# A change to a kernel

A Trainium2 kernel in Tile. Each change is traced through the code before it is run; then its result is given, and at the end why.

## The inputs

From the reference program:

~~~python
D_MODEL = 1024
BATCH = 1
SEQ = 1024
DEPTH = 1
EPS = 1e-6
CONV_WIDTH = 4
N_BRANCHES = 3
GMLP_WIDTH = D_MODEL
GMLP_GROUPS = 8
GMLP_GROUP_DIM = GMLP_WIDTH // GMLP_GROUPS
GMLP_CHUNK = 128
LRU_WIDTH = D_MODEL
LRU_HEADS = 8
LRU_HEAD_DIM = LRU_WIDTH // LRU_HEADS
LRU_C = 8.0
SSD_WIDTH = D_MODEL
SSD_HEAD_DIM = 64
SSD_HEADS = SSD_WIDTH // SSD_HEAD_DIM
SSD_GROUPS = 4
SSD_HEADS_PER_GROUP = SSD_HEADS // SSD_GROUPS
SSD_STATE = 128
SSD_CHUNK = 128
SSD_CONV_DIM = SSD_WIDTH + 2 * SSD_GROUPS * SSD_STATE
MLP_HIDDEN = 4 * D_MODEL
GMLP_IN = 2 * GMLP_WIDTH
LRU_IN = 2 * LRU_WIDTH
SSD_IN = SSD_WIDTH + SSD_CONV_DIM + SSD_HEADS
GATE_IN = N_BRANCHES * D_MODEL
D_IN = GMLP_IN + LRU_IN + SSD_IN + GATE_IN
SPLIT_POINTS = (GMLP_IN,
                GMLP_IN + LRU_IN,
                GMLP_IN + LRU_IN + SSD_WIDTH,
                GMLP_IN + LRU_IN + SSD_WIDTH + SSD_CONV_DIM,
                GMLP_IN + LRU_IN + SSD_IN)
~~~

The reference program's inputs, by name, type and shape:

~~~text
x: float32 [1, 1024, 1024]
norm_mix_g: float32 [1, 1024]
w_in: float32 [1, 1024, 10256]
b_gate: float32 [1, 3, 1024]
gmlp_ln_g: float32 [1, 1024]
gmlp_ln_b: float32 [1, 1024]
gmlp_w_s: float32 [1, 8, 128, 128]
gmlp_b_s: float32 [1, 8, 128]
lru_conv_w: float32 [1, 4, 1024]
lru_conv_b: float32 [1, 1024]
lru_w_r: float32 [1, 8, 128, 128]
lru_b_r: float32 [1, 1024]
lru_w_i: float32 [1, 8, 128, 128]
lru_b_i: float32 [1, 1024]
lru_lambda: float32 [1, 1024]
ssd_conv_w: float32 [1, 4, 2048]
ssd_conv_b: float32 [1, 2048]
ssd_dt_bias: float32 [1, 16]
ssd_a_log: float32 [1, 16]
ssd_d: float32 [1, 16]
ssd_norm_g: float32 [1, 1024]
w_branch_a: float32 [1, 1024, 1024]
w_branch_b: float32 [1, 1024, 1024]
w_branch_c: float32 [1, 1024, 1024]
w_out: float32 [1, 1024, 1024]
norm_mlp_g: float32 [1, 1024]
w_mlp_up: float32 [1, 1024, 4096]
w_mlp_down: float32 [1, 4096, 1024]
final_norm_g: float32 [1024]
~~~

## The kernel

This version passes the check below. Parts that the changes do not touch are left out, as marked.

~~~python
from contextlib import ExitStack
import concourse.bass as bass
import concourse.tile as tile
from concourse import mybir
from concourse._compat import with_exitstack
from concourse.masks import make_identity
F32 = mybir.dt.float32
F32R = mybir.dt.float32r
I32 = mybir.dt.int32
AF = mybir.ActivationFunctionType
ALU = mybir.AluOpType
ENG = mybir.EngineType
IN_ORDER = {ENG.PE, ENG.Activation}
P = 128
T = 1024
D = 1024
KD = D // P
NCH = T // P
HF = 512
EPS = 1e-6
GELU_C = 0.044715
GELU_S = 0.7978845608028654
C_U, C_V, C_XB, C_GATE, C_Z, C_XBC, C_DT, C_G = 0, 1024, 2048, 3072, 4096, 5120, 7168, 7184
VBLOCKS = ((678, 346, False), (0, 340, True), (340, 338, False))
SPACER = 40
WARM = 18
AHEAD = 2
@with_exitstack
def trunk_kernel(ctx: ExitStack, tc: tile.TileContext, x, norm_mix_g, w_in, b_gate, gmlp_ln_g, gmlp_ln_b,
# ... lines 30 to 36 left out
    base = ctx.enter_context(tc.tile_pool(name="base", bufs=1))
    wp = ctx.enter_context(tc.tile_pool(name="w", bufs=6))
    rawp = ctx.enter_context(tc.tile_pool(name="raw", bufs=2))
    small = ctx.enter_context(tc.tile_pool(name="small", bufs=1))
    auxp = ctx.enter_context(tc.tile_pool(name="auxps", bufs=4, space=bass.MemoryType.PSUM))
    wide = ExitStack()
    first = ExitStack()
    rowsp = first.enter_context(tc.tile_pool(name="rowsps", bufs=4, space=bass.MemoryType.PSUM))
    dram = ctx.enter_context(tc.tile_pool(name="scratch", bufs=1, space=bass.MemoryType.DRAM))
    normed = ExitStack()
    xp = normed.enter_context(tc.tile_pool(name="xn", bufs=16, side="right"))
    acts = ExitStack()
    pools = [acts.enter_context(tc.tile_pool(name="act", bufs=15))]
    mixers, vectors = ExitStack(), ExitStack()
    halfp = mixers.enter_context(tc.tile_pool(name="half", bufs=16))
    lrup = vectors.enter_context(tc.tile_pool(name="lruw", bufs=1))
    const = vectors.enter_context(tc.tile_pool(name="const", bufs=1))
    uid = [0]
    def nm(s):
        uid[0] += 1
        return f"{s}_{uid[0]}"
    def act(shape=(P, T), dt=F32):
        return pools[0].tile(list(shape), dt, tag="act", name=nm("a"))
    def half_(shape=(P, HF), dt=F32):
        return halfp.tile(list(shape), dt, tag="half", name=nm("h"))
    def aux():
        return auxp.tile([P, HF], F32, tag="aux", name=nm("aux"))
    def sm(n, tag, dt=F32, bufs=None):
        return small.tile([P, n], dt, tag=tag, name=nm(tag), bufs=bufs)
# ... lines 66 to 71 left out
    def hsl(h):
        return slice(h * HF, h * HF + HF)
    def v_load(bi, k2, pool):
        c0, n, has_dt = VBLOCKS[bi]
        raw = pool.tile([P, 2, HF], F32, tag="raw", name=nm("raw")) if pool else act((P, 2, HF))
        rsl = slice(k2 * 256, k2 * 256 + 256)
        nc.sync.dma_start(out=raw[:, :, :n], in_=w_in[rsl, C_V + c0:C_V + c0 + n].rearrange("(k p) e -> p k e", p=P))
        if has_dt:
            nc.sync.dma_start(out=raw[:, :, n:n + 16], in_=w_in[rsl, C_DT:C_DT + 16].rearrange("(k p) e -> p k e", p=P))
        return raw
    def rsqrt_col(dst, v, scale, e):
        nh, r, q = sm(1, "rsq_v", bufs=2), sm(1, "rsq_r", bufs=2), sm(1, "rsq_q", bufs=2)
        ts(out=r, in0=v, scalar1=scale, scalar2=e, op0=ALU.mult, op1=ALU.add)
        ts(out=nh, in0=r, scalar1=-0.5, scalar2=None, op0=ALU.mult)
        ts(out=r.bitcast(I32), in0=r.bitcast(I32), scalar1=-0.5, scalar2=float(0x5F3759DF), op0=ALU.mult, op1=ALU.add)
        for i in range(3):
            stt(out=q, in0=r, scalar=nh, in1=r, op0=ALU.mult, op1=ALU.mult)
            stt(out=(dst if i == 2 else r), in0=q, scalar=1.5, in1=r, op0=ALU.add, op1=ALU.mult)
    def rsqrt_cols(dst, v, scale, e):
        n = v.shape[-1]
        nh, r, q = (sm(4, f"rsqn_{i}")[:, :n] for i in "vrq")
        ts(out=r, in0=v, scalar1=scale, scalar2=e, op0=ALU.mult, op1=ALU.add)
        ts(out=nh, in0=r, scalar1=-0.5, scalar2=None, op0=ALU.mult)
        ts(out=r.bitcast(I32), in0=r.bitcast(I32), scalar1=-0.5, scalar2=float(0x5F3759DF), op0=ALU.mult, op1=ALU.add)
        gtt, gts = nc.gpsimd.tensor_tensor, nc.gpsimd.tensor_scalar
        for i in range(3):
            gtt(out=q, in0=r, in1=r, op=ALU.mult)
            gtt(out=q, in0=q, in1=nh, op=ALU.mult)
            gts(out=q, in0=q, scalar1=1.0, scalar2=1.5, op0=ALU.mult, op1=ALU.add)
            gtt(out=(dst if i == 2 else r), in0=q, in1=r, op=ALU.mult)
    def split(dst_hi, dst_lo, src, eng=None, cast=None):
        if cast:
            cast.tensor_copy(out=dst_hi, in_=src)
        else:
            actv(dst_hi, src, AF.Copy)
        (eng or nc.vector).tensor_tensor(out=dst_lo, in0=src, in1=dst_hi.bitcast(F32), op=ALU.subtract)
    class Pairs:
        def __init__(self, *new):
            self.t, self.new = {}, new
        def tile(self, part, half, kp):
            if (part, half, kp) not in self.t:
                self.t[part, half, kp] = self.new[half % len(self.new)]((P, 2, 4, P), F32R)
            return self.t[part, half, kp]
        def rhs(self, part, k, half):
            return self.tile(part, half, k // 2)[:, k % 2]
        def tok(self, part, k, c):
            return self.tile(part, c // 4, k // 2)[:, k % 2, c % 4]
    class Whole:
        def __init__(self, hi, lo):
            self.p = (hi, lo)
        def rhs(self, part, k, half):
            return self.p[part][k][:, hsl(half)]
    def transpose_rows(row):
        ps = [rowsp.tile([P, HF], F32, tag="rps", name=nm("rps")) for _ in range(2)]
        for k in range(KD):
            nc.tensor.transpose(out=ps[k // 4][:, k % 4 * P:(k % 4 + 1) * P], in_=row[:, k * P:(k + 1) * P], identity=ident)
        return ps
    def x_high(ps, c, q):
        for k in range(4 * q, 4 * q + 4):
            actv(X.tok(0, k, c), ps[q][:, k % 4 * P:(k % 4 + 1) * P], AF.Identity, scale=g2c[:, k:k + 1])
    def x_low(ps, c, q):
        for k in range(4 * q, 4 * q + 4):
            stt(out=X.tok(1, k, c), in0=ps[q][:, k % 4 * P:(k % 4 + 1) * P], scalar=g2c[:, k:k + 1],
                in1=X.tok(0, k, c).bitcast(F32), op0=ALU.mult, op1=ALU.subtract)
    def w_pair(in_w):
        if not in_w:
            return act((P, 2, HF), F32R), act((P, 2, HF), F32R)
        return [wp.tile([P, 2, HF], F32R, tag="w", name=nm("wb")) for _ in range(2)]
    def v_weights(bi, k2s=range(4), eng=None, cast=None):
# ... lines 141 to 143 left out
        for k2 in k2s:
# ... lines 145 to 149 left out
            else:
                for k in range(2):
                    hi, lo = half_(dt=F32R), half_(dt=F32R)
                    split(hi[:, :nt], lo[:, :nt], raw[:, k, :nt], eng, cast)
                    out_.append((hi[:, :nt], lo[:, :nt]))
        return out_
    X = Pairs(lambda shape, dt_: xp.tile(list(shape), dt_, tag="xn", name=nm("xn")))
    def load_rows(rws, parts):
        r = 0
        for a in parts:
            nc.sync.dma_start(out=rws[r:r + a.shape[0], :P], in_=a)
            r += a.shape[0]
    def columns(name, rws, n, pool=const):
        ps = aux()
        nc.tensor.transpose(out=ps[:, :n], in_=rws[:n, :P], identity=ident[:n, :n])
        cols = pool.tile([P, n], F32, name=name)
        nc.vector.tensor_copy(out=cols, in_=ps[:, :n])
        return cols
    def rows_of(a):
        return a.rearrange("(n p) -> n p", p=P)
# ... lines 170 to 185 left out
    def gelu2(dst, ps, w):
        sq = act()[:, :w]
        actv(sq, ps, AF.Square)
        stt(out=sq, in0=sq, scalar=1.0 / GELU_C, in1=ps, op0=ALU.add, op1=ALU.mult)
        actv(sq, sq, AF.Tanh, scale=GELU_S * GELU_C)
        stt(out=dst, in0=sq, scalar=1.0, in1=ps, op0=ALU.add, op1=ALU.mult)
    dtb = const.tile([P, 16], F32, name="dtb")
    al = const.tile([P, 16], F32, name="al")
    dtr = const.tile([P, NCH, 16], F32, name="dtr")
    dcol = const.tile([P, 8], F32, name="dcol")
    bs = const.tile([P, 8, P], F32, name="bs")
    wT = const.tile([P, 8, P], F32, name="wT")
    acs = const.tile([P, P], F32, name="acs")
    nacs = const.tile([P, P], F32, name="nacs")
    v2 = [None] * NCH
    v_raw = [[None] * 4 for _ in VBLOCKS]
    def v_matmuls(bi, wk, c, ps, ks):
        c0, n, has_dt = VBLOCKS[bi]
        nt = n + (16 if has_dt else 0)
        for k in ks:
            for i, (a, w) in enumerate(((0, 0), (0, 1), (1, 0))):
                mm(ps[:, :nt], X.tok(a, k, c), wk[k][w], start=(k == 0 and i == 0), stop=(k == KD - 1 and i == 2))
    def v_chunk(bi, wk, c):
        c0, n, has_dt = VBLOCKS[bi]
        nt = n + (16 if has_dt else 0)
        ps = aux()
        v_matmuls(bi, wk, c, ps, range(KD))
        gelu2(v2[c][:, c0:c0 + n], ps[:, :n], n)
        if has_dt:
            tt(out=dtr[:, c, :], in0=ps[:, n:nt], in1=dtb, op=ALU.add)
    def v_block(bi, wk):
        for c in range(NCH):
            v_chunk(bi, wk, c)
    def gelu_in(c):
        c0, n, _ = VBLOCKS[0]
        ps, sq = v_ps[c], act()[:, :n]
        actv(sq, ps[:, :n], AF.Square)
        stt(out=sq, in0=sq, scalar=1.0 / GELU_C, in1=ps[:, :n], op0=ALU.add, op1=ALU.mult)
        return sq
    def gelu_out(c, sq):
        c0, n, _ = VBLOCKS[0]
        actv(sq, sq, AF.Tanh, scale=GELU_S * GELU_C)
        stt(out=v2[c][:, c0:c0 + n], in0=sq, scalar=1.0, in1=v_ps[c][:, :n], op0=ALU.add, op1=ALU.mult)
    with tc.manual_schedule():
        rows, v_ps, xt = [], [None] * NCH, [None] * NCH
        def row_load(c):
            rows.append(act())
            nc.sync.dma_start(out=rows[c], in_=x[c * P:(c + 1) * P, :])
# ... lines 234 to 245 left out
        ident = base.tile([P, P], F32, name="ident")
        make_identity(nc, ident)
        ones = base.tile([P, P], F32, name="ones")
        nc.vector.memset(ones, 1.0)
        one_r = base.tile([P, P], F32R, name="one_r")
        tri = const.tile([P, P], F32, name="tri")
        nc.gpsimd.affine_select(out=tri, in_=ones, pattern=[[1, P]], compare_op=ALU.is_ge, fill=0.0,
                                base=0, channel_multiplier=-1)
        g2c = base.tile([P, 2 * KD], F32, name="g2c")
        eps_z = base.tile([P, 1], F32, name="eps_z")
# ... lines 256 to 258 left out
        def row_sum(c):
            actv(v2[NCH - 1], rows[c], AF.Square, accum_out=ss[:, c:c + 1])
        def row_root(a, b):
            (rsqrt_col if a in (0, 2) else rsqrt_cols)(rs[:, a:b], ss[:, a:b], 1.0 / D, EPS)
        def row_scale(c, pool=False):
            if pool:
                nc.gpsimd.tensor_scalar(out=rows[c], in0=rows[c], scalar1=rs[:, c:c + 1], scalar2=0.0, op0=ALU.mult, op1=ALU.add)
            else:
                ts(out=rows[c], in0=rows[c], scalar1=rs[:, c:c + 1], scalar2=None, op0=ALU.mult)
        def v_start(c, ks):
            if ks[0] == 0:
                v_ps[c] = aux()
            v_matmuls(0, wv0, c, v_ps[c], ks)
# ... lines 272 to 356 left out
    mainp = wide.enter_context(tc.tile_pool(name="mainps", bufs=2, space=bass.MemoryType.PSUM))
    va = columns("va", acs, P, base)
    BG, LNG, LNB, LCB, LBR, LBI, LAM, SNG, SCB, LCW = 0, 24, 32, 40, 48, 56, 64, 72, 80, 96
    ts(out=va[:, SNG:SNG + 8], in0=va[:, SNG:SNG + 8], scalar1=512 ** 0.5, scalar2=None, op0=ALU.mult)
    vb = columns("vb", nacs, 64)
    vh = base.tile([P, P], F32, name="vh")
    ts(out=vh, in0=va, scalar1=0.5, scalar2=None, op0=ALU.mult)
    scw = const.tile([P, 64], F32, name="scw")
    ts(out=scw, in0=vb, scalar1=0.5, scalar2=None, op0=ALU.mult)
    nlam = const.tile([P, 8], F32, name="nlam")
    ts(out=nlam, in0=va[:, LAM:LAM + 8], scalar1=-1.0, scalar2=None, op0=ALU.mult)
    spl = const.tile([P, 8], F32, name="spl")
    softplus(spl, nlam)
    s1 = const.tile([P, 8], F32, name="s1")
    ts(out=s1, in0=spl, scalar1=-2.0, scalar2=None, op0=ALU.mult)
    s2 = const.tile([P, 8], F32, name="s2")
    ts(out=s2, in0=spl, scalar1=-4.0, scalar2=None, op0=ALU.mult)
    def position_weights():
        wps = [mainp.tile([P, T], F32, tag="ps", name=nm("ps"))[:, hsl(0)] for _ in range(2)]
# ... lines 376 to 397 left out
    def w4(shape=(P, T), dt=F32):
        return wp.tile(list(shape), dt, tag="w", name=nm("wt"))
    def r4(shape=(P, T), dt=F32):
        return rawp.tile(list(shape), dt, tag="raw", name=nm("rt"))
    def seventh(ps, lhs, rhs, new):
        n = 0
        for kk in range(4):
            for l, r in ((0, 0), (0, 1), (1, 0)):
                mm(ps, lhs[l][kk], rhs[r][kk], start=(new and n == 0), stop=(n == 11), skip_group_check=not new)
                n += 1
    class Weights:
        def __init__(self, src, col, new):
            self.new = new
            self.a, self.b = r4((P, KD, P)), act((P, KD, P))
            for t, c0 in ((self.a, col), (self.b, col + P)):
                nc.sync.dma_start(out=t, in_=src[:, c0:c0 + P].rearrange("(k p) e -> p k e", p=P))
            self.op = {}
        def both(self, names, t):
            hi, lo = self.new((P, KD, P), F32R), self.new((P, KD, P), F32R)
            split(hi, lo, t)
            for i, n in enumerate(names):
                self.op[n] = [[p[:, 4 * i + kk, :] for kk in range(4)] for p in (hi, lo)]
        def cast1(self):
            self.both(("A11", "A12"), self.a)
        def sums1(self):
            self.s12, self.s34 = act((P, KD, P)), act((P, KD, P))
            tt(out=self.s12[:, 0:4], in0=self.b[:, 0:4], in1=self.b[:, 4:8], op=ALU.add)
            tt(out=self.s34[:, 0:4], in0=self.a[:, 0:4], in1=self.b[:, 0:4], op=sub)
        def sums2(self):
            tt(out=self.s12[:, 4:8], in0=self.s12[:, 0:4], in1=self.a[:, 0:4], op=sub)
            tt(out=self.s34[:, 4:8], in0=self.a[:, 4:8], in1=self.s12[:, 4:8], op=sub)
        def cast12(self):
            self.both(("S1", "S2"), self.s12)
        def cast34(self):
            self.both(("S3", "S4"), self.s34)
        def cast22(self):
            t = act((P, KD, P), F32R)
            split(t[:, 0:4], t[:, 4:8], self.b[:, 4:8])
            self.op["A22"] = [[t[:, 4 * p + kk, :] for kk in range(4)] for p in range(2)]
    def wtile(src):
        raw = rawp.tile([P, KD, P], F32, tag="raw", name=nm("raw"))
        nc.sync.dma_start(out=raw, in_=src.rearrange("(k p) e -> p k e", p=P))
        hi = wp.tile([P, KD, P], F32R, tag="w", name=nm("wh"))
        lo = wp.tile([P, KD, P], F32R, tag="w", name=nm("wl"))
        actv(hi, raw, AF.Copy)
        actv(lo, hi.bitcast(F32), AF.Copy, scale=-1.0)
        nc.gpsimd.dma_start(out=lo, in_=raw, accum_op=ALU.add)
        return hi, lo
    queue, ready, pending, within, early = [], [], [], [], []
    def unit(src, a, post):
        queue.append((src, a, post))
    def later(gen):
        pending.append(gen)
    def step(of=pending):
        for g_ in list(of):
            try:
                next(g_)
            except StopIteration:
                of.remove(g_)
    def ahead(n):
        while len(ready) < min(n, len(queue)):
            ready.append(wtile(queue[len(ready)][0]))
    def product(ps, w, a, ks, halves=(0, 1)):
        n = 3 * ks[0]
        for k in ks:
            for wi, ai in ((0, 0), (0, 1), (1, 0)):
                for h in halves:
                    mm(ps[:, hsl(h)], w[wi][:, k, :], a.rhs(ai, k, h), start=(n == 0), stop=(n == 3 * KD - 1))
                n += 1
    MID = 4
    BESIDE = {11: (('ask', 2),), 12: (('ask', 3),), 13: (('ask', 4), ('mix', 2),), 14: (('mix', 3),), 15: (('mix', 4),), 17: (('ask', 5),), 18: (('ask', 6),), 19: (('ask', 7), ('mix', 5),), 20: (('mix', 6),), 21: (('mix', 7),), 23: (('ask', 0),), 24: (('ask', 1), ('pair', 0),), 25: (('mix', 0),), 26: (('mix', 1), ('load', 0),)}
    SEGMENTS = (1, 1, 1, 1, 0, 0, 0, 0, 1, 1, 1, 1)
    count = []
    def beside():
        u = len(count)
        count.append(u)
        for what, g in BESIDE.get(u, ()):
            if what == "ask":
                v_group(g)
            else:
                later(mix(g) if what == "mix" else forms_back() if what == "load" else first_pair())
        if u < len(SEGMENTS):
            for _ in range(SEGMENTS[u]):
                step(early)
    def one_unit():
        ahead(AHEAD + 1)
        src, a, post = queue.pop(0)
        w = ready.pop(0)
        ps = mainp.tile([P, T], F32, tag="ps", name=nm("ps"))
        product(ps, w, a, range(MID))
        step(within)
        product(ps, w, a, range(MID, KD))
        post(ps)
        beside()
        step()
    def run():
        early.append(x_forms())
        while queue:
            one_unit()
    def unit_in(col, post):
        unit(w_in[:, col:col + P], X, post)
    latest = []
    def conv(dst, ps, taps, bias):
        latest[:] = [actv(dst, ps, AF.Identity, scale=taps[3], bias=bias).ins]
        for j in (1, 2, 3):
            stt(out=dst[:, j:], in0=ps[:, :T - j], scalar=taps[3 - j], in1=dst[:, j:], op0=ALU.mult, op1=ALU.add)
    yd = {b: dram.tile([KD, P, T], F32, name=f"y{b}_d") for b in "abc"}
    gd = [dram.tile([KD, P, T], F32, name=f"g{b}_d") for b in range(3)]
    yr_d = dram.tile([KD, P, T], F32, name="yr_d")
    hr_d = dram.tile([KD, P, T], F32, name="hr_d")
    ym_d = dram.tile([KD, P, T], F32, name="ym_d")
    xf_d = dram.tile([4, 2, 2, P, T], F32, name="xf_d")
    dt = const.tile([P, NCH, 16], F32, name="dt")
    na = const.tile([P, 16], F32, name="na")
    adt = const.tile([P, NCH, 16], F32, name="adt")
    etot = const.tile([P, P], F32, name="etot")
    w2 = const.tile([P, NCH, 16], F32, name="w2")
    acs_d = dram.tile([2, P, P], F32, name="acs_d")
    acs_v = acs_d.rearrange("t (c h) l -> t c h l", h=16)
    def dt_stages():
        softplus(dt.rearrange("p c h -> p (c h)"), dtr.rearrange("p c h -> p (c h)"))
        tc.keep_in_program_order(actv(na, al, AF.Exp))
        ts(out=adt, in0=dt, scalar1=-1.0, scalar2=None, op0=ALU.mult)
        tt(out=adt, in0=adt, in1=na.unsqueeze(1).to_broadcast([P, NCH, 16]), op=ALU.mult)
        yield
        adt_f = adt.rearrange("p c h -> p (c h)")
        ps_a = aux()
        mm(ps_a[:, :P], tri, adt_f, start=True, stop=True)
        mm(ps_a[:, P:2 * P], ones, adt_f, start=True, stop=True)
        nc.vector.tensor_copy(out=acs, in_=ps_a[:, :P])
# ... lines 528 to 543 left out
    def rows_in(g, E, half):
        for q in (2 * half, 2 * half + 1):
            e = E[q] = act((P, 2, 4, P))
            for cc in range(2):
                nc.gpsimd.dma_start(out=e[:, cc], in_=acs_v[0, 2 * q + cc, 4 * g:4 * g + 4, :].partition_broadcast(P))
    def ssd_units(g):
        S = {}
        def xbc(key, ct):
            def post(ps):
                c = act()
                conv(c, ps, [scw[:, j * 16 + ct:j * 16 + ct + 1] for j in range(4)], vh[:, SCB + ct:SCB + ct + 1])
                t = act()
                actv(t, c, AF.Tanh)
                stt(out=c, in0=t, scalar=1.0, in1=c, op0=ALU.add, op1=ALU.mult)
                S[key] = c
                if key == "x1":
                    E = {}
                    rows_in(g, E, 0)
                    within.append(ssd_stages(g, S, E))
# ... lines 563 to 567 left out
    def ssd_stages(g, S, E):
# ... lines 569 to 572 left out
        def tok(c):
            return slice(c * P, (c + 1) * P)
        def chunks_into(q):
            return min(2, NCH - 1 - 2 * q)
        def s1_(half):
            for j in range(2):
                t = er[half, j] = half_((P, 4, P))
                for h in range(2):
                    c0 = 4 * half + (half == 0)
                    nc.gpsimd.dma_start(out=t[64 * h:64 * h + 64, c0 - 4 * half:], in_=acs_v[1, c0:half * 4 + 4, 4 * g + 2 * j + h, :].partition_broadcast(64))
            for q in (2 * half, 2 * half + 1):
# ... lines 584 to 588 left out
                ev = ps.rearrange("p (c h d) -> p c h d", c=2, h=4)
                xdt[q], xw[q] = half_((P, 2, 4, 64)), half_((P, 2, 4, 64))
                tt(out=xdt[q], in0=ev, in1=dt[:, 2 * q:2 * q + 2, hs].unsqueeze(3).to_broadcast([P, 2, 4, 64]), op=ALU.mult)
                n = chunks_into(q)
# ... lines 593 to 599 left out
            for i in range(4):
                c = half * 4 + i
                mm(cb[half][:, tok(i)], Bf[:, tok(c)], Cf[:, tok(c)], start=True, stop=True)
            cbm[half] = half_((P, 4, P))
            tt(out=cbm[half], in0=cb[half].rearrange("p (c l) -> p c l", c=4), in1=tri.unsqueeze(1).to_broadcast([P, 4, P]), op=ALU.mult)
            later(decay(half))
# ... lines 606 to 618 left out
        def s2_(half):
            for q in (2 * half, 2 * half + 1):
                if q == 0:
                    pv[0] = half_((P, 2, 256))
                st = aux()
                for cc in range(chunks_into(q)):
                    mm(st[:, cc * 256:cc * 256 + 256], Bt[:, 2 * q + cc, :], xw[q][:, cc].rearrange("p h d -> p (h d)"), start=True, stop=True)
                for cc in range(chunks_into(q)):
                    c = 2 * q + cc
                    if cc == 1:
                        pv[q + 1] = half_((P, 2, 256))
                    dst = pv[(c + 1) // 2][:, (c + 1) % 2, :]
                    if c == 0:
# ... lines 632 to 670 left out
    PLAIN, GM = 6, 2
    def lru_units(h):
        S = {}
        def post_x(ps):
            xb = S["xb"] = act()
            conv(xb, ps, [va[:, LCW + j * 8 + h:LCW + j * 8 + h + 1] for j in range(4)], va[:, LCB + h:LCB + h + 1])
            wraw = lrup.tile([P, 256], F32, tag="lr", name=nm("lr"))
            tc.keep_in_program_order(nc.sync.dma_start(out=wraw[:, :P], in_=lru_w_r[0, h]))
            tc.keep_in_program_order(nc.sync.dma_start(out=wraw[:, P:], in_=lru_w_i[0, h]))
            S["w"] = [lrup.tile([P, 256], F32R, tag=f"lw{i}", name=nm("lw")) for i in range(2)]
            split(S["w"][0], S["w"][1], wraw)
            S["xs"] = []
            for half in range(2):
                p_ = half_(dt=F32R), half_(dt=F32R)
                split(p_[0], p_[1], xb[:, hsl(half)])
                S["xs"].append(p_)
            if h < PLAIN:
                later(stages(False))
        def post_g(ps):
            S["g2"] = act()
            gelu2(S["g2"], ps, T)
            later(stages(True))
        def stages(gated):
# ... lines 694 to 697 left out
            for half in range(2):
                tk = hsl(half)
                tri_ = []
                for q in range(2):
                    ps = aux()
                    for n, (wi, ai) in enumerate(((0, 0), (0, 1), (1, 0))):
                        mm(ps, w[wi][:, q * P:(q + 1) * P], S["xs"][half][ai], start=(n == 0), stop=(n == 2))
                    t = half_()
                    o = (LBR, LBI)[q] + h
                    latest[:] = [actv(t, ps, AF.Tanh, scale=0.5, bias=vh[:, o:o + 1]).ins]
                    tri_.append(t)
                tr, ti = tri_
                m = half_()
                actv(m, tr, AF.Exp, scale=s2[:, h:h + 1], bias=s2[:, h:h + 1])
                actv(tr, tr, AF.Tanh, scale=s1[:, h:h + 1], bias=s1[:, h:h + 1])
# ... lines 713 to 727 left out
            unit_in(C_GATE + h * P, post_g)
    v_of = {}
    def v_group(g):
        v_of[g] = act((P, NCH, P))
        nc.gpsimd.dma_start(out=v_of[g], in_=vn_d[:, g * P:(g + 1) * P].rearrange("(c p) d -> p c d", p=P))
    ya = {}
    def mix(g):
        vg = v_of.pop(g)
        y = ya[g] = act()
        for half in range(2):
            ps = aux()
            for i in range(4):
                mm(ps[:, i * P:(i + 1) * P], vg[:, half * 4 + i, :], wT[:, g, :], start=True, stop=True)
            stt(out=y[:, hsl(half)].rearrange("p (c t) -> p c t", t=P), in0=ps.rearrange("p (c t) -> p c t", t=P),
                scalar=vh[:, LNG + g:LNG + g + 1], in1=bs[:, g, :].unsqueeze(1).to_broadcast([P, 4, P]), op0=ALU.mult, op1=ALU.add)
        if g >= GM:
            nc.gpsimd.dma_start(out=ym_d[g], in_=ya.pop(g))
        yield
    def gmlp_unit(g):
        def post(ps):
            u2, y = act(), ya.pop(g)
            gelu2(u2, ps, T)
            tt(out=y, in0=y, in1=u2, op=ALU.mult)
            nc.gpsimd.dma_start(out=yd["a"][g], in_=y)
        unit_in(C_U + g * P, post)
    two = (P, 2, HF)
    XF = {n: [[X.rhs(part, 4 * kh + kk, th) for kk in range(4)] for part in range(2)]
          for n, kh, th in (("B11", 0, 0), ("B21", 1, 0), ("B22", 1, 1), ("T3", 0, 1))}
    def x_forms():
        for kp in range(2):
            def quarter(part, kh, th):
                return X.tile(part, th, 2 * kh + kp).bitcast(F32)
            def store(i, t):
                pr = act((P, 2, 4, P), F32R), act((P, 2, 4, P), F32R)
                split(pr[0], pr[1], t)
                for part in range(2):
                    nc.gpsimd.dma_start(out=xf_d[i, part, kp], in_=pr[part].bitcast(F32).rearrange("p k c l -> p (k c l)"))
            t3, d, e = act((P, 2, 4, P)), act((P, 2, 4, P)), act((P, 2, 4, P))
            tt(out=t3, in0=quarter(0, 1, 1), in1=quarter(0, 0, 1), op=sub)
            tt(out=e, in0=quarter(1, 1, 1), in1=quarter(1, 0, 1), op=sub)
            tt(out=t3, in0=t3, in1=e, op=ALU.add)
            yield
            store(3, t3)
            tt(out=d, in0=quarter(0, 0, 0), in1=t3, op=ALU.add)
            tt(out=d, in0=quarter(1, 0, 0), in1=d, op=ALU.add)
            yield
            store(2, d)
            tt(out=e, in0=quarter(0, 1, 1), in1=d, op=sub)
            tt(out=e, in0=quarter(1, 1, 1), in1=e, op=ALU.add)
            store(1, e)
            yield
            tt(out=d, in0=quarter(0, 1, 0), in1=d, op=sub)
            tt(out=d, in0=quarter(1, 1, 0), in1=d, op=ALU.add)
            store(0, d)
            yield
    def forms_back():
        for n in ("T1", "T2", "T4"):
            XF[n] = [[None] * 4, [None] * 4]
        def back(n, new, kps=range(2)):
            i = ("T4", "T1", "T2").index(n)
            for kp in kps:
                for part in range(2):
                    if n == "T4":
                        t = act(two, F32R)
                        nc.sync.dma_start(out=t.bitcast(F32).rearrange("p k e -> p (k e)"), in_=xf_d[i, part, kp])
                        XF[n][part][2 * kp:2 * kp + 2] = [t[:, kk] for kk in range(2)]
                    else:
                        for kk in range(2):
                            t = XF[n][part][2 * kp + kk] = half_(dt=F32R)
                            nc.sync.dma_start(out=t.bitcast(F32), in_=xf_d[i, part, kp][:, hsl(kk)])
        back("T1", half_)
        yield
        back("T2", half_)
        while queue:
            yield
        for kp in range(2):
            for part in range(2):
                nc.sync.dma_start(out=X.tile(part, 1, kp).bitcast(F32).rearrange("p k c l -> p (k c l)"), in_=xf_d[3, part, kp])
        back("T4", act)
    actx_pool = []
    def actx(dt=F32):
        return actx_pool[0].tile(list(two), dt, tag="actx", name=nm("x"))
    class Pair:
        def __init__(self, kind, br, e):
            self.kind, self.br, self.e, self.o, self.y = kind, br, e, {}, {}
            self.w = Weights(w_in, {"t": C_G + br * D, "z": C_Z, "g": C_GATE, "u": C_U}[kind] + e * P, w4)
        def mul(self, ps, left, right, new):
            seventh(ps, self.w.op[left], XF[right], new)
        def gate(self, half, b, src=None):
            o = self.o[half][:, b]
            if self.kind == "t":
                col = BG + self.br * 8 + self.e + b
                actv(o, o if src is None else src, AF.Tanh, scale=0.5, bias=vh[:, col:col + 1])
            elif src is not None:
                actv(o, src, AF.Copy)
        def part(self, d, half):
            return d[self.e:self.e + 2, :, hsl(half)].rearrange("e p t -> p e t")
        def rows(self, half):
            if self.kind != "t":
                self.y[half] = actx(F32R)
                nc.sync.dma_start(out=self.y[half].bitcast(F32), in_=self.part({"z": yr_d, "g": hr_d, "u": ym_d}[self.kind], half))
        def done(self, half):
            if self.kind == "t":
                nc.gpsimd.dma_start(out=self.part(gd[self.br], half), in_=self.o[half])
            else:
                later({"z": self.post_z, "g": self.post_g, "u": self.post_g}[self.kind](half))
        def post_g(self, half):
            o, y, t = self.o[half], self.y[half].bitcast(F32), actx()
            actv(t, o, AF.Square)
            stt(out=t, in0=t, scalar=1.0 / GELU_C, in1=o, op0=ALU.add, op1=ALU.mult)
            actv(t, t, AF.Tanh, scale=GELU_S * GELU_C)
            yield
            stt(out=o, in0=t, scalar=1.0, in1=o, op0=ALU.add, op1=ALU.mult)
            yield
            tt(out=o, in0=o, in1=y, op=ALU.mult)
            nc.gpsimd.dma_start(out=self.part(yd["b" if self.kind == "g" else "a"], half), in_=o)
        def post_z(self, half):
            o, y, t = self.o[half], self.y[half], actx()
            s, r, q = t[:, 0], t[:, 0], t[:, 1]
            if half == 0:
                for _ in range(3):
                    yield
            actv(t, o, AF.Tanh, scale=0.5)
            stt(out=o, in0=t, scalar=1.0, in1=o, op0=ALU.add, op1=ALU.mult)
            yield
            tt(out=o, in0=o, in1=y.bitcast(F32), op=ALU.mult)
            actv(t, o, AF.Square)
            tt(out=s, in0=s, in1=t[:, 1], op=ALU.add)
            yield
            actv(y[:, 0], s, AF.Copy)
            yield
            tt(out=y[:, 1], in0=s, in1=y[:, 0].bitcast(F32), op=sub)
            yield
            yield
            yield
            vs = aux()
            for i in range(2):
# ... lines 865 to 879 left out
        def p1(self):
            self.b1 = gps.tile([P, HF], F32, tag="gps", name=nm("gps"))
            self.mul(self.b1, "A11", "B11", True)
            self.o[0] = act(two)
            actv(self.o[0][:, 0], self.b1, AF.Copy)
        def p2(self):
            b0 = gps.tile([P, HF], F32, tag="gps", name=nm("gps")) if prev else aux()
            self.mul(b0, "A12", "B21", True)
            tt(out=self.o[0][:, 0], in0=b0, in1=self.o[0][:, 0], op=ALU.add)
        def p5(self):
            self.b2 = aux()
            self.mul(self.b2, "S1", "T1", True)
            self.o[1] = act(two)
            actv(self.o[1][:, 1], self.b2, AF.Copy)
            self.gate(0, 0)
            self.rows(1)
        def p6(self):
            self.mul(self.b1, "S2", "T2", False)
            actv(self.o[1][:, 0], self.b1, AF.Copy)
        def p3(self):
            self.mul(self.b2, "S4", "B22", False)
            tt(out=self.o[1][:, 0], in0=self.b2, in1=self.o[1][:, 0], op=ALU.add)
        def p7(self):
            self.mul(self.b1, "S3", "T3", False)
            tt(out=self.o[1][:, 1], in0=self.b1, in1=self.o[1][:, 1], op=ALU.add)
            for b in range(2):
                self.gate(1, b)
            self.done(1)
            self.rows(0)
        def p4(self):
            self.mul(self.b1, "A22", "T4", False)
            self.gate(0, 1, self.b1)
            self.done(0)
    ORDER_P = "tzttguzttguzttgzttuttt"
# ... lines 914 to 919 left out
    def first_pair():
        z = Pair(*pairs.pop(0))
        cur.append(z)
        yield
        z.w.cast1()
        z.w.sums1()
        z.w.sums2()
        yield
        z.w.cast12()
# ... lines 929 to 934 left out
    vn_d = dram.tile([T, D], F32, name="vn_d")
# ... lines 936 to 952 left out
    gps = gatep.enter_context(tc.tile_pool(name="gateps", bufs=4, space=bass.MemoryType.PSUM, reuse_waits="tile"))
    late, more = [], []
    def act3(shape=(P, T), dt=F32):
        return late[0].tile(list(shape), dt, tag="act3", name=nm("b"))
    def act1(shape=(P, T), dt=F32):
        return more[0].tile(list(shape), dt, tag="act1", name=nm("c"))
    BRANCHES = (("c", 2, w_branch_c), ("b", 1, w_branch_b), ("a", 0, w_branch_a))
    ORDER = (("A12", "B21"), ("A11", "B11"), ("S1", "T1"), ("S4", "B22"), ("S2", "T2"), ("S3", "T3"), ("A22", "T4"))
    NM = len(BRANCHES) * len(ORDER)
    L, R, OP, gate_in, merged, prior, mps, defer = {}, {}, {}, {}, {}, {}, {}, {}
    last = []
    M = Pairs(act3)
    def w_view(b, name, h):
        eh, kh = int(name[1]) - 1, int(name[2]) - 1
        r0 = kh * HF + 256 * h
        return BRANCHES[b][2][0][r0:r0 + 256, hsl(eh)].rearrange("(k p) e -> p k e", p=P)
    def y_view(b, name, h):
        kh, th = int(name[1]) - 1, int(name[2]) - 1
        return yd[BRANCHES[b][0]][4 * kh + 2 * h:4 * kh + 2 * h + 2, :, hsl(th)].rearrange("k p t -> p k t")
    def w_load(b, name, new, key=None):
        L[b, key or name] = [new(two) for _ in range(2)]
        for h, t in enumerate(L[b, key or name]):
            nc.sync.dma_start(out=t, in_=w_view(b, name, h))
    def y_load(b, name):
        R[b, name] = [act1(two) for _ in range(2)]
        for h, t in enumerate(R[b, name]):
            nc.sync.dma_start(out=t, in_=y_view(b, name, h))
    def y_first(b, new):
        R[b, "first"] = [new(two, F32R) for _ in range(2)]
        for h, t in enumerate(R[b, "first"]):
            nc.sync.dma_start(out=t.bitcast(F32), in_=y_view(b, "B21", h))
    def gate_load(b, eh, th):
        for j in range(2):
            t = gate_in[b, eh, th, j] = act(two)
            e = 4 * eh + 2 * j
            nc.scalar.dma_start(out=t, in_=gd[BRANCHES[b][1]][e:e + 2, :, hsl(th)].rearrange("e p t -> p e t"))
    def add_into(out_, in_):
        nc.gpsimd.dma_start(out=out_, in_=in_, accum_op=ALU.add)
    def sums_load(b):
        w_load(b, "A21", w4, "S")
        for h in range(2):
            add_into(L[b, "S"][h], w_view(b, "A22", h))
    def op_new(b, i, side):
        if b == 0 and i == 0:
            return act
        if i == 0:
            return act3 if side == 0 else act1
        if b == 2:
            return {(2, 1): act, (4, 1): act, (5, 1): act1, (6, 0): act, (6, 1): act1}.get((i, side), act3)
        return act3
    def make(b, i, s):
        side, h = (s // 2) ^ (i == 3), s % 2
        new = op_new(b, i, side)
        pr = OP.setdefault((b, i), ([], []))[side]
        if side == 0:
            src = L[b, ("A12", "A11", "S", "A12", "S", "A21", "A22")[i]][h]
            hi, lo = new(two, F32R), new(two, F32R)
            split(hi, lo, src)
            if i == 2:
# ... lines 1012 to 1018 left out
        elif i == 0:
            lo = R[b, "first"][h]
            hi = new(two, F32R)
            split(hi, lo, lo.bitcast(F32))
        else:
            hi, lo = new(two, F32R), new(two, F32R)
            split(hi, lo, R[b, ("", "B11", "B11", "B22", "B11", "B12", "B21")[i]][h])
            r = lambda name: R[b, name][h]
# ... lines 1027 to 1061 left out
    def to_operand(q, j, t):
        eh, th = q
        tv = t.rearrange("p k (c l) -> p k c l", c=4)
        h_, l_ = M.tile(0, th, 2 * eh + j), M.tile(1, th, 2 * eh + j)
        actv(h_, tv, AF.Copy, scale=0.5)
        stt(out=l_, in0=tv, scalar=0.5, in1=h_.bitcast(F32), op0=ALU.mult, op1=ALU.subtract)
# ... lines 1068 to 1093 left out
        q, of = {1: ((0, 0), 0), 4: ((0, 1), 3), 5: ((1, 1), 2), 6: ((1, 0), None)}[r]
# ... lines 1095 to 1125 left out
    def wo_load(nb, k2):
        t = wo_raw[nb, k2] = r4(two)
        nc.sync.dma_start(out=t, in_=w_out[k2 * 256:k2 * 256 + 256, hsl(nb)].rearrange("(k p) e -> p k e", p=P))
    def wo_make(nb, k2):
        hi, lo = w_pair(nb == 0 and k2 < 3)
        split(hi, lo, wo_raw.pop((nb, k2)))
        wo[nb] += [(hi[:, k, :], lo[:, k, :]) for k in range(2)]
        if nb * 4 + k2 + 2 < 8:
            wo_load(*divmod(nb * 4 + k2 + 2, 4))
    vectors.close()
    gx = ExitStack()
    actx_pool.append(gx.enter_context(tc.tile_pool(name="actx", bufs=4, reuse_waits="tile")))
# ... lines 1138 to 1183 left out
    for n in list(XF):
        if n != "T4":
            del XF[n]
    mixers.close()
    more.append(mixers.enter_context(tc.tile_pool(name="act1", bufs=12, reuse_waits="tile")))
    normed.close()
    late.append(ctx.enter_context(tc.tile_pool(name="act3", bufs=16, side="right", reuse_waits="tile")))
# ... lines 1191 to 1197 left out
    aux2p = ctx.enter_context(tc.tile_pool(name="aux2ps", bufs=4, space=bass.MemoryType.PSUM, reuse_waits="tile"))
    def aux2():
        return aux2p.tile([P, HF], F32, tag="aux2", name=nm("aux2"))
# ... lines 1201 to 1210 left out
    pools[0] = ctx.enter_context(tc.tile_pool(name="act2", bufs=27, reuse_waits="tile"))
    skipped = [act() for _ in range(25)]
    H = []
    def residual(c):
        h = act()
        nc.scalar.dma_start(out=h, in_=x[c * P:(c + 1) * P, :])
        H.append(h)
# ... lines 1218 to 1220 left out
    NF = w_up.shape[1] // P
    NS = NF // 2
    h_d = dram.tile([NCH, P, D], F32, name="h_d")
    FORMS = ("A11", "A12", "A22", "S1", "S2", "S3", "S4")
    u_d = dram.tile([len(FORMS), NS, P, HF], F32, name="u_d")
    def out_products(ps, nb, c, ks):
        for k in ks:
            for a, w in ((0, 0), (0, 1), (1, 0)):
                mm(ps, M.tok(a, k, c), wo[nb][k][w], start=(k == 0 and a + w == 0), stop=(k == KD - 1 and a == 1))
    def add_half(c, nb, ps):
        tt(out=H[c][:, hsl(nb)], in0=ps, in1=H[c][:, hsl(nb)], op=ALU.add)
# ... lines 1232 to 1251 left out
    def row_rms(row, junk):
        ssum = sm(1, "ssum", bufs=2)
        actv(junk, row, AF.Square, accum_out=ssum)
        rs = sm(1, "rs", bufs=2)
        rsqrt_col(rs, ssum, 1.0 / D, EPS)
        return rs
    def norm_scale(row):
        xn = act()
        rs = row_rms(row, xn)
        ts(out=xn, in0=row, scalar1=rs, scalar2=None, op0=ALU.mult)
        return xn
    def transpose_plain(xn, c):
        th = c // 4
        for q in range(2):
            ps = aux()
            for i in range(4):
                k = q * 4 + i
                nc.tensor.transpose(out=ps[:, i * P:(i + 1) * P], in_=xn[:, k * P:(k + 1) * P], identity=ident)
            for i in range(4):
                k = q * 4 + i
                if (th, k // 2) not in Nf:
                    Nf[th, k // 2] = act((P, 2, HF))
                actv(Nf[th, k // 2][:, k % 2, (c % 4) * P:(c % 4 + 1) * P], ps[:, i * P:(i + 1) * P], AF.Identity, scale=g2c[:, KD + k:KD + k + 1])
    forms = {}
    def form(name, ts_, new):
        pr = []
        for t in ts_:
            hi, lo = new((P, 2, HF), F32R), new((P, 2, HF), F32R)
            split(hi, lo, t)
            pr.append((hi, lo))
        forms[name] = [[pr[kk // 2][part][:, kk % 2, :] for kk in range(4)] for part in range(2)]
    def quad(th, kh):
        return [Nf[th, 2 * kh], Nf[th, 2 * kh + 1]]
    def square_relu(c):
        actv(c, c, AF.Relu)
        actv(c, c, AF.Square)
    class Super:
        def __init__(self, s, w):
            self.s, self.w = s, w
        def mul(self, ps, left, right, new):
            seventh(ps, self.w.op[left], forms[right], new)
        def store(self, names, t):
            i = FORMS.index(names[0])
            if len(names) == 1:
                nc.gpsimd.dma_start(out=u_d[i, self.s], in_=t)
            else:
                nc.gpsimd.dma_start(out=u_d[i:i + 2, self.s].rearrange("f p t -> p f t"), in_=t.rearrange("p (f t) -> p f t", f=2))
        def p1(self):
            self.b1 = aux2()
            self.mul(self.b1, "A11", "B11", True)
            self.o0 = act()
            actv(self.o0[:, hsl(0)], self.b1, AF.Copy)
        def p2(self):
            b0 = aux()
            self.mul(b0, "A12", "B21", True)
            c = self.o0[:, hsl(0)]
            tt(out=c, in0=b0, in1=c, op=ALU.add)
        def square_first(self):
            c = self.o0[:, hsl(0)]
            square_relu(c)
            self.store(("A11",), c)
        def square_low(self, b):
            square_relu((self.o0, self.o1)[b][:, hsl(1)])
        def p5(self):
            self.b2 = aux()
            self.mul(self.b2, "S1", "T1", True)
            self.o1 = act()
            actv(self.o1[:, hsl(1)], self.b2, AF.Copy)
        def p6(self):
            self.mul(self.b1, "S2", "T2", False)
            actv(self.o0[:, hsl(1)], self.b1, AF.Copy)
        def p3(self):
            self.mul(self.b2, "S4", "B22", False)
            c = self.o0[:, hsl(1)]
            tt(out=c, in0=self.b2, in1=c, op=ALU.add)
        def p7(self):
            self.mul(self.b1, "S3", "T3", False)
            c = self.o1[:, hsl(1)]
            tt(out=c, in0=self.b1, in1=c, op=ALU.add)
        def sums(self):
            self.s12, self.s34 = act(), act()
            a11, a21, a22 = self.o0[:, hsl(0)], self.o0[:, hsl(1)], self.o1[:, hsl(1)]
            tt(out=self.s34[:, hsl(0)], in0=a11, in1=a21, op=sub)
            tt(out=self.s12[:, hsl(0)], in0=a21, in1=a22, op=ALU.add)
            tt(out=self.s12[:, hsl(1)], in0=self.s12[:, hsl(0)], in1=a11, op=sub)
            self.store(("S1", "S2"), self.s12)
        def p4(self):
            self.mul(self.b1, "A22", "T4", False)
            c = self.o1[:, hsl(0)]
            actv(c, self.b1, AF.Relu)
            actv(c, c, AF.Square)
        def last_sum(self):
            tt(out=self.s34[:, hsl(1)], in0=self.o1[:, hsl(0)], in1=self.s12[:, hsl(1)], op=sub)
            self.store(("A12", "A22"), self.o1)
            self.store(("S3", "S4"), self.s34)
    NJ = NF // KD
    BURSTS = (("S1", "T1"), ("S4", "B22"), ("A12", "B21"), ("A11", "B11"), ("S2", "T2"), ("S3", "T3"), ("A22", "T4"))
    NB = NJ * len(BURSTS)
    W2, U2, OPS = {}, {}, {}
    def dn_weights(j, name, new):
        if j == NJ:
            return
        kh, nb = int(name[1]) - 1, int(name[2]) - 1
        src = w_dn[j * D:(j + 1) * D, hsl(nb)].rearrange("(k h p) e -> h p k e", h=2, p=P)[kh]
        W2[j, name] = [new((P, 2, HF)) for _ in range(2)]
        for i, t in enumerate(W2[j, name]):
            nc.sync.dma_start(out=t, in_=src[:, 2 * i:2 * i + 2])
    def dn_rows(n, new):
        if n >= NB:
            return
        j, i = divmod(n, 7)
        f = FORMS.index(BURSTS[i][0])
        U2[n] = [new((P, 2, HF)) for _ in range(2)]
        for h, t in enumerate(U2[n]):
            nc.sync.dma_start(out=t, in_=u_d[f, 4 * j + 2 * h:4 * j + 2 * h + 2].rearrange("s p t -> p s t"))
    def dn_prepare(n):
        j, i = divmod(n, 7)
        left, right = BURSTS[i]
        B = lambda name: W2[j, name]
        rows = U2.pop(n)
        wnew = act3 if n % 3 == 0 else act
        if right == "T1":
            W2[j, "T1"] = [act((P, 2, HF)) for _ in range(2)]
        src = {"T1": "T1", "T2": "T1", "T3": "B12", "T4": "B21"}.get(right, right)
        w, u = [], []
        for h in range(2):
            if right == "T1":
                tt(out=B("T1")[h], in0=B("B12")[h], in1=B("B11")[h], op=sub)
            hi, lo = wnew((P, 2, HF), F32R), wnew((P, 2, HF), F32R)
            split(hi, lo, B(src)[h])
            w.append((hi, lo))
            if right == "B22":
                tt(out=B("T1")[h], in0=B("B22")[h], in1=B("T1")[h], op=sub)
            elif right == "B21":
                tt(out=B("B21")[h], in0=B("B21")[h], in1=B("T1")[h], op=sub)
            elif right == "B11":
                tt(out=B("B12")[h], in0=B("B22")[h], in1=B("B12")[h], op=sub)
# ... lines 1389 to 1392 left out
        elif right == "T3":
            dn_weights(j + 1, "B12", act)
        elif right == "T4":
            dn_weights(j + 1, "B21", w4)
        for h in range(2):
# ... lines 1398 to 1404 left out
    def dn_steps():
        for n in range(NB):
            yield from dn_prepare(n)
# ... lines 1408 to 1425 left out
    def advance(gen):
        next(gen, None)
    def plain_weights():
        pr = []
        for b in range(2):
            t = r4((P, KD, P))
            nc.sync.dma_start(out=t, in_=w_up[:, b * P:(b + 1) * P].rearrange("(k p) e -> p k e", p=P))
            hi, lo = w4((P, KD, P), F32R), w4((P, KD, P), F32R)
            pr.append((t, hi, lo))
        return pr
    def plain(z, b, half, w):
        ps = (aux2 if half == 0 else aux)()
        n = 0
        for k in range(KD):
            f = forms[f"B{k // 4 + 1}{half + 1}"]
            for l, r in ((0, 0), (0, 1), (1, 0)):
                mm(ps, w[1 + l][:, k, :], f[r][k % 4], start=(n == 0), stop=(n == 3 * KD - 1))
                n += 1
        o = (z.o0, z.o1)[b][:, hsl(half)]
        actv(o, ps, AF.Relu)
        return o
    with tc.manual_schedule():
# ... lines 1448 to 1479 left out
        plain(z0, 1, 0, w0[1])
        T1 = [act((P, 2, HF)) for _ in range(2)]
        T2 = [act((P, 2, HF)) for _ in range(2)]
        for j in range(2):
            tt(out=T1[j], in0=n12[j], in1=n11[j], op=sub)
        z1.p1()
        form("T1", T1, act3)
        z1.p2()
        for j in range(2):
            tt(out=T2[j], in0=n22[j], in1=T1[j], op=sub)
        form("T2", T2, act3)
        weights[1].cast34()
        plain(z0, 0, 1, w0[0])
# ... lines 1493 to 1495 left out
        for j in range(2):
            tt(out=n21[j], in0=n21[j], in1=T2[j], op=sub)
        plain(z0, 1, 1, w0[1])
        weights[2] = Weights(w_up, 4 * P, w4)
        z1.p5()
        form("T4", n21, act)
        z1.p6()
        weights[2].cast1()
# ... lines 1504 to 1583 left out
        H = [None] * NCH
# ... lines 1585 to 1591 left out
        half = NCH // 2
# ... lines 1593 to 1595 left out
        def square_sum(c, nb):
            actv(act()[:, :HF], H[c][:, hsl(nb)], AF.Square, accum_out=squares[c // half][nb][:, c % half:c % half + 1])
        def weigh(c, nb):
            if c not in scaled:
                scaled[c] = act()
            tt(out=scaled[c][:, hsl(nb)], in0=H[c][:, hsl(nb)], in1=fg[:, hsl(nb)], op=ALU.mult)
        def out_half(c, nb, eng, queue):
            o, rs = scaled[c][:, hsl(nb)], root[:, c % half:c % half + 1]
            if eng is nc.vector:
                ts(out=o, in0=o, scalar1=rs, scalar2=None, op0=ALU.mult)
            else:
                actv(o, o, AF.Identity, scale=rs)
            queue.dma_start(out=out[c * P:(c + 1) * P, hsl(nb)], in_=o)
        def rows_first(p):
            o = scaled[p]
            actv(o, o, AF.Identity, scale=root[:, p:p + 1])
            nc.sync.dma_start(out=out[p * P:(p + 1) * P, :], in_=o)
        def roots_first():
            tt(out=mean, in0=squares[0][0], in1=squares[0][1], op=ALU.add)
            ts(out=mean, in0=mean, scalar1=1.0 / D, scalar2=EPS, op0=ALU.mult, op1=ALU.add)
            actv(root, mean, AF.Sqrt)
        def refine_first():
            nc.vector.reciprocal(out=root, in_=root)
            tt(out=step_, in0=root, in1=root, op=ALU.mult)
            tt(out=step_, in0=step_, in1=mean, op=ALU.mult)
            ts(out=step_, in0=step_, scalar1=-0.5, scalar2=1.5, op0=ALU.mult, op1=ALU.add)
            tt(out=root, in0=root, in1=step_, op=ALU.mult)
        def root_last(p):
            q = slice(p, p + 1)
            actv(root[:, q], squares[1][0][:, q], AF.Sqrt, scale=1.0 / D, bias=known[:, q])
        def refine_last(p):
            q = slice(p, p + 1)
            stt(out=mean[:, q], in0=squares[1][0][:, q], scalar=1.0 / D, in1=known[:, q], op0=ALU.mult, op1=ALU.add)
            ts(out=mean[:, q], in0=mean[:, q], scalar1=-0.5, scalar2=None, op0=ALU.mult)
            nc.vector.reciprocal(out=root[:, q], in_=root[:, q])
            stt(out=step_[:, q], in0=root[:, q], scalar=mean[:, q], in1=root[:, q], op0=ALU.mult, op1=ALU.mult)
            stt(out=root[:, q], in0=step_[:, q], scalar=1.5, in1=root[:, q], op0=ALU.add, op1=ALU.mult)
# ... lines 1633 to 1669 left out
_INS = ['x', 'norm_mix_g', 'w_in', 'b_gate', 'gmlp_ln_g', 'gmlp_ln_b', 'gmlp_w_s', 'gmlp_b_s', 'lru_conv_w',
# ... lines 1671 to 1673 left out
_OUTS = [((1, 1024, 1024), 'float32')]
def kernel(**inputs):
# ... lines 1676 to 1682 left out
    for name in _INS:
        a = _np.ascontiguousarray(inputs[name])
        arrays[f"in_{name}_dram"] = a
        args.append(nc.dram_tensor(f"in_{name}_dram", a.shape, _mybir.dt.from_np(a.dtype), kind="ExternalInput").ap())
    for i, (shape, dtype) in enumerate(_OUTS):
        dt = _mybir.dt.from_np(_np.dtype(dtype))
        args.append(nc.dram_tensor(f"out_{i}_dram", shape, dt, kind="ExternalOutput").ap())
# ... lines 1690 to 1694 left out
~~~

## The check

Each version is built for the chip and then run in the instruction-level simulator with its race detector on. The run must end, and the outputs must be finite and agree with the reference within bounds. A version can fail by a data race, a semaphore race, a deadlock, NaN or inf, wrong values, a read of memory that it has not written, or a refusal by the build. The simulator fills memory that was never written with NaN and refuses most reads of bytes that still belong to an earlier tile. Tile gives a tile its slot at its first write; tiles of one tag take their slots in the order in which the code first writes them, while other ready work may be reordered; a deadlock over slots is found when the kernel is built. The race detector takes semaphore waits and drains, with what follows from them, as order. Queue order serves between TensorE's matmuls and transposes, except in the row-tile case below; on another engine it does not order a compute instruction's write after an earlier compute instruction's read, whatever the distance. It also counts as data races, when nothing orders them, two engines on one PSUM bank and 32-partition quadrant, reads included; two matmuls from different row tiles of one tiling mode into one bank and quadrant; and two Pool instructions in which different Q7 cores both read or both write the same 16 partitions, the cores being counted from each operand's start partition. A wait on an engine's compute instruction covers its earlier compute instructions. Most reads of SBUF or PSUM bytes last written under another tensor's name are refused, padding included.

## Change 1, to the kernel above

~~~diff
--- before.py
+++ after.py
@@ -465,8 +465,8 @@
                     mm(ps[:, hsl(h)], w[wi][:, k, :], a.rhs(ai, k, h), start=(n == 0), stop=(n == 3 * KD - 1))
                 n += 1
     MID = 4
-    BESIDE = {11: (('ask', 2),), 12: (('ask', 3),), 13: (('ask', 4), ('mix', 2),), 14: (('mix', 3),), 15: (('mix', 4),), 17: (('ask', 5),), 18: (('ask', 6),), 19: (('ask', 7), ('mix', 5),), 20: (('mix', 6),), 21: (('mix', 7),), 23: (('ask', 0),), 24: (('ask', 1), ('pair', 0),), 25: (('mix', 0),), 26: (('mix', 1), ('load', 0),)}
-    SEGMENTS = (1, 1, 1, 1, 0, 0, 0, 0, 1, 1, 1, 1)
+    BESIDE = {11: (('ask', 2),), 12: (('ask', 3),), 13: (('ask', 4), ('mix', 2),), 14: (('mix', 3),), 15: (('mix', 4),), 17: (('ask', 5),), 18: (('ask', 6),), 19: (('ask', 7), ('mix', 5),), 20: (('mix', 6),), 21: (('mix', 7),), 23: (('ask', 0),), 24: (('ask', 1), ('load', 0), ('pair', 0),), 25: (('mix', 0),), 26: (('mix', 1),)}
+    SEGMENTS = (1, 1, 1, 1, 0, 0, 0, 0, 0, 0, 0, 0, 0, 1, 1, 1, 1)
     count = []
     def beside():
         u = len(count)
~~~

### Trace

1. Diff, hunk by hunk.
 - `BESIDE`: `('load', 0)` moves from key 26 to key 24, placed before `('pair', 0)`. Key 26 keeps only `('mix', 1)`. This touches when `forms_back()` writes T1 and T2 (tag "half", 16 slots) and reads `xf_d`.
 - `SEGMENTS`: ones at u = 0..3 and 8..11 become ones at u = 0..3 and 13..16. This touches when `x_forms` runs for kp = 1 (tag "act", 15 slots; `xf_d` writes).

2. Segment count. `x_forms` yields four times per kp, eight in all, and `store(0, d)` for kp = 1 lies before the eighth yield. The new tuple still has 4 + 4 = 8 ones, so every store is issued, the last at u = 16.

3. Is `xf_d` written before it is read? `back("T1", half_)` reads `xf_d[1]` at u = 24 or later, and `store(1, e)` for kp = 1 is at u = 15. T2 reads index 2, stored at u = 14. All reads follow their writes in program order, and Tile tracks the dependency. The X tiles that `x_forms` reads are overwritten only after `while queue: yield` ends. Closed.

4. Act pressure at u = 13..16. `ask` gives v tiles 2, 3, 4 at u = 11, 12, 13; mixes consume them at 13, 14, 15.
 - u = 13: three v tiles plus t3 and e, then y of mix(2): up to 6 beside what the units hold.
 - u = 14: v 3 and 4, t3, e and two `pr`: 6.
 - Before the change, kp = 1 at u = 8..11 peaked near 4 or 5.
 Whether 15 slots cover this depends on `ssd_stages`, `s3_` and `stages`, partly left out. It stays open.

5. How many units does `run` process? SSD has 2 x tiles (256 columns per group), B and C: 4 × 4 = 16. LRU has 8 `post_x` units, with `C_GATE` units only for the heads outside `PLAIN = 6`: 2 more. `ORDER_P` agrees: three "g" pairs cover six gate tiles and three "u" pairs cover six u tiles, leaving two of each. `GM = 2` gives two gmlp units. Total 16 + 10 + 2 = 28, numbered 0..27.

6. Which units are last? `gmlp_unit`'s post does `ya.pop(g)`, and for g = 0 and 1 `ya[g]` is made by `mix(g)`. `later(mix(0))` is at u = 25, run by the `step()` ending unit 25; `mix(1)` runs at the end of unit 26. So gmlp 0 cannot be before unit 26, nor gmlp 1 before 27. They are units 26 and 27, and unit 25 is an LRU or SSD unit whatever the hidden queue order.

7. Half slots, new order. `one_unit` does `post(ps)`, `beside()`, `step()`.
 - End of unit 24: `forms_back` runs its first part, `back("T1", half_)`: 2 kp × 2 parts × 2 kk = 8 half tiles.
 - End of unit 25: `back("T2", half_)`: 8 more.
 Together 16, the whole of `bufs=16`. They are read by `self.mul(self.b2, "S1", "T1", True)` and `self.mul(self.b1, "S2", "T2", False)` for each Pair, after `run` has finished, until `mixers.close()`. None is released during units 26 and 27.

8. Does unit 25 still need half slots at that point? Take each possible kind.
 - LRU gate: `S["xs"]` (four half tiles) came from an earlier `post_x`, and `later(stages(True))` is appended in unit 25's post, hence behind `forms_back` in `pending`. When T2 is requested, T1 holds 8 and `xs` 4, still to be read by `stages`. T2 finds 4 slots for 8 tiles. The remaining ones wait for `stages`' matmuls; `stages` also asks `t = half_()` and `m = half_()`, later tiles of the same tag that come behind T2. A cycle.
 - LRU x: the same four `xs`, read later.
 - SSD: its outputs are consumed in `ssd_stages`, which takes half tiles (`xdt[q]`, `xw[q]`, `cbm[half]`, `pv`) in stages run at `step(within)` of later units, after all 16 slots are T1 and T2. Those tiles never get a slot before the Pairs, and the Pairs' z parts need the `yr_d` that they lead to.
 Every kind closes the cycle.

9. Could the old version avoid this? T1 was requested at the end of unit 26 and T2 at the end of unit 27, with unit 25's generators already ahead in `pending`, so mixer work came first. The difference is exactly the two units moved. The exact yields of `stages` are left out, but the finding needs only later half requests.

10. `('load')` ahead of `('pair')`: `first_pair` uses act, raw and w tiles, not half. Only its step order changes; no new hazard.

11. Weighing: the act pressure of step 4 is possible, while the half overcommitment of steps 7 and 8 follows from printed lines for every admissible queue order. Slots of one tag are taken in program order, so the wait cannot be reordered away. The forecast is a deadlock over the "half" slots, found when the kernel is built.

Verdict before the run: it deadlocks (chance of passing: 6 in 100).

### Result

The version deadlocked.

~~~text
DeadlockException: Deadlock detected!
Tile aux_754_4853 (needed by I-4854, InstMatmult from kernel.py::740) is waiting for a slot of tag 'aux' of pool 'auxps' (bufs=4); all of that tag's slots are held by aux_743_4806, aux_745_4812, aux_748_4828, aux_750_4834.
Tile h_737_4793 (needed by I-4794, InstDMACopy from kernel.py::797) is waiting for a slot of tag 'half' of pool 'half' (bufs=16); all of that tag's slots are held by h_698_4604, h_710_4661, h_711_4663, h_712_4665, h_713_4667, h_714_4669, h_715_4671, h_716_4673, h_717_4675, h_730_4779, h_731_4781, h_732_4783, h_733_4785, h_734_4787, h_735_4789, h_736_4791.
If the tiles on a line above must be live at the same time, raise bufs= for their tag or give some of them another tag.
  line 1690, in kernel: with _tile.TileContext(nc) as tc:
~~~

## Trying a fix

Steps 7 and 8 found it. On the half line, h_710 to h_717 are T1, h_730 to h_736 are T2, h_698 is older, and h_737 is T2's eighth. The aux line's aux_754 is mix's, behind aux_743 to aux_750, likely unit 25's stages. T2 must follow that work.

~~~diff
--- before.py
+++ after.py
@@ -466,5 +466,5 @@
                 n += 1
     MID = 4
-    BESIDE = {11: (('ask', 2),), 12: (('ask', 3),), 13: (('ask', 4), ('mix', 2),), 14: (('mix', 3),), 15: (('mix', 4),), 17: (('ask', 5),), 18: (('ask', 6),), 19: (('ask', 7), ('mix', 5),), 20: (('mix', 6),), 21: (('mix', 7),), 23: (('ask', 0),), 24: (('ask', 1), ('load', 0), ('pair', 0),), 25: (('mix', 0),), 26: (('mix', 1),)}
+    BESIDE = {11: (('ask', 2),), 12: (('ask', 3),), 13: (('ask', 4), ('mix', 2),), 14: (('mix', 3),), 15: (('mix', 4),), 17: (('ask', 5),), 18: (('ask', 6),), 19: (('ask', 7), ('mix', 5),), 20: (('mix', 6),), 21: (('mix', 7),), 23: (('ask', 0),), 24: (('ask', 1), ('pair', 0),), 25: (('mix', 0), ('load', 0),), 26: (('mix', 1),)}
     SEGMENTS = (1, 1, 1, 1, 0, 0, 0, 0, 0, 0, 0, 0, 0, 1, 1, 1, 1)
     count = []
@@ -797,4 +797,5 @@
                             nc.sync.dma_start(out=t.bitcast(F32), in_=xf_d[i, part, kp][:, hsl(kk)])
         back("T1", half_)
+        yield
         yield
         back("T2", half_)
~~~

T1 now follows the generator appended by unit 25's post, and T2 returns to the end of unit 27, where the passing kernel asked for it. T1 still loads one unit earlier than there, and SEGMENTS stays changed. The new risk is that hidden work of units 26 and 27 needs more than the eight half slots left beside T1. Act pressure looks safe, since the message names no act tile. A pass is likely. Chance of passing: 85 in 100.

The patched version passed the check.

The pass confirms that the build finds slots with T1 at the end of unit 25 and T2 at the end of unit 27, and that the changed `SEGMENTS` passes the check beside them; the patched version was not run on a chip. The patch cures the shortage. It gives up T2's earlier load, one of T1's two units and the place ahead of `('pair', 0)`. Neither hunk was tested alone, so the added `yield` is not proven necessary.

## Why change 1 failed

The rule, from the stated check, is that slots of one tag are taken in program order: a half tile requested behind T2 cannot pass it, even when that tile's work is what would free the slots T2 lacks. Before the change, T1 came at the end of unit 26 and T2 at the end of unit 27, so the generators of unit 25 stepped ahead of both.

On a chip. The build stops while the instructions are being ordered, so no program exists and nothing reaches a chip.

The trace in hindsight. Step 7 decided it, with step 8's point that half tiles requested behind T2 get no slot.

Step 3 is false in "T2 reads index 2, stored at u = 14": `store(2, d)` follows the second yield, so for kp = 1 it is at u = 15. Step 4's "t3, e and two `pr`: 6" omits d, first written at u = 14: v 3, v 4, t3, d, e and two `pr` are 7.

Step 8's "T2 finds 4 slots for 8 tiles" and its cycle through `xs` are not what the message shows: at the stop T2 held 7, and one older tile, whose owner no printed line fixes, held the last slot. The matmuls of `stages` take "aux" slots and no half slot, so they could run and release `xs`. That half requests behind T2 were what stuck fits the four held aux slots, since `actv(t, ps, AF.Tanh` needs a half tile to release one, but it is inferred: no printed line shows what the last use of h_698 waits for.

Step 8's "Every kind closes the cycle" rested in part on left-out lines. Step 4's doubt was not this failure: the message shows no "act" wait, and the patched version passed with the changed `SEGMENTS` kept.

To carry over. When a prefetch into a shared tag is moved earlier, add its long-lived tiles to those still live and compare with `bufs`. Then see whether work issued behind it needs the same tag before those tiles are released.
